# A change to a kernel

A Trainium2 kernel in raw Bass. Each change is traced through the code before it is run; then its result is given, and at the end why.

## The inputs

From the reference program:

~~~python
D_MODEL = 1024
BATCH = 1
SEQ = 512
DEPTH = 1
DEC_BATCH = 8
DEC_SEQ = 8
PAST_LEN = 4096
PAGE_SIZE = 128
D_MIX = D_MODEL
DN_HEADS = 4
DN_DK = 128
DN_DV = 128
DN_QK = DN_HEADS * DN_DK
DN_V = DN_HEADS * DN_DV
DN_CONV = 4
DN_CHUNK = 64
QKV_DIM = 2 * DN_QK + DN_V
SG_GROUPS = 4
SG_CH = (D_MIX - DN_V) // SG_GROUPS
SG_WIDTH = SG_GROUPS * SG_CH
SG_CHUNK = 128
P_IN = QKV_DIM + DN_V + 2 * DN_HEADS + 2 * SG_WIDTH
MEM_LEN = 256
MEM_HEADS = 4
MEM_HD = D_MODEL // MEM_HEADS
PEER_HEADS = 8
PEER_NKEYS = 128
PEER_NEXP = PEER_NKEYS * PEER_NKEYS
PEER_DKEY = 128
PEER_TOPK = 16
PEER_BLOCK = 128
EPS = 1e-6
kernel_name = 'hymba_deltanet_sgu_peer_step'
F32 = jnp.float32
~~~

The reference program's inputs, by name, type and shape:

~~~text
x_prompt: float32 [1, 512, 1024]
x_sample: float32 [8, 8, 1024]
state_delta: float32 [1, 8, 4, 128, 128]
state_conv: float32 [1, 8, 3, 1536]
cache_mem_k: float32 [1, 8, 256, 4, 256]
cache_mem_v: float32 [1, 8, 256, 4, 256]
mem_prompt: float32 [1, 256, 1024]
w_in: float32 [1, 1024, 3080]
conv_w: float32 [1, 4, 1536]
a_log: float32 [1, 4]
dt_bias: float32 [1, 4]
o_norm_g: float32 [1, 128]
sg_ln_g: float32 [1, 4, 128]
sg_ln_b: float32 [1, 4, 128]
sg_w: float32 [1, 4, 128, 128]
sg_b: float32 [1, 4, 128]
w_out: float32 [1, 1024, 1024]
norm_mix_g: float32 [1, 1024]
norm_mem_g: float32 [1, 1024]
mem_norm_g: float32 [1, 1024]
w_mq: float32 [1, 1024, 1024]
w_mk: float32 [1, 1024, 1024]
w_mv: float32 [1, 1024, 1024]
w_mo: float32 [1, 1024, 1024]
norm_ffn_g: float32 [1, 1024]
peer_wq: float32 [1, 1024, 1024]
peer_keys: float32 [1, 8, 2, 128, 64]
peer_u: float32 [1, 16384, 1024]
peer_v: float32 [1, 16384, 1024]
final_norm_g: float32 [1024]
~~~

## The kernel

This version passes the check below. Parts that the changes do not touch are left out, as marked.

~~~python
from contextlib import ExitStack
import numpy as np
import concourse.bass as bass
from concourse import mybir
F32 = mybir.dt.float32
F32R = mybir.dt.float32r
BF16 = mybir.dt.bfloat16
U32 = mybir.dt.uint32
ALU = mybir.AluOpType
ACT = mybir.ActivationFunctionType
AX = mybir.AxisListType.X
P = 128
D = 1024
KT = D // P
SEQ = 512
NB = 8
DS = 8
NS = NB * DS
NT = SEQ + NS
# ... lines 20 to 25 left out
NKEY = 128
# ... lines 27 to 31 left out
C_ID, C_INCL, C_STRICT, C_ONES, C_IOTA, C_LVL = 0, 128, 256, 384, 512, 640
# ... lines 33 to 70 left out
class Chain:
    def __init__(self, eng, sem):
        self.eng, self.sem, self.n = eng, sem, 0
# ... lines 74 to 80 left out
def norm_sums(pe, cst, sq, ps, n, squares, sums, bank=0):
# ... lines 82 to 87 left out
def norm_root(act, cst, ps, n, rstd, sums, roots, bank=0):
    act.wait_ge(sums, 1)
    act.activation(rstd[:, 0:n].rearrange("p (a n) -> p a n", a=2), ps[:, bank:bank + 2, 0:n // 2], ACT.Sqrt,
                   bias=cst[:, C_EPS:C_EPS + 1], scale=1.0 / D).then_inc(roots, 1)
# ... lines 92 to 108 left out
class SplitTiles:
    def __init__(self, nc, ctx, sem, name, first=None):
        sb = lambda n, s, dt=F32: ctx.enter_context(nc.sbuf_tensor(name + n, s, dt))
        self.raw = sb("w_raw", [P, 3, KT, P])
        if first is None:
            hi, lo = sb("w_hi", [P, 2, KT, P], F32R), sb("w_lo", [P, 2, KT, P], F32R)
            self.hi, self.lo = [hi[:, 0], hi[:, 1]], [lo[:, 0], lo[:, 1]]
        else:
            self.hi, self.lo = ([nc.alloc_sbuf_tensor_at(name + n, [P, KT, P], F32R, offset=first + i * 4 * D)[:, :, :]]
                                for i, n in enumerate(("w_hi0", "w_lo0")))
        self.loaded = [sem(f"{name}w_loaded{i}") for i in range(3)]
        self.high, self.low, self.used = sem(name + "w_high"), sem(name + "w_low"), sem(name + "w_used")
    def second(self, nc, ctx, name):
        for n, x in (("w_hi1", self.hi), ("w_lo1", self.lo)):
            x.append(ctx.enter_context(nc.sbuf_tensor(name + n, [P, KT, P], F32R))[:, :, :])
# ... lines 124 to 138 left out
    def products(self, pe, m, ps, slot, xhi, xlo, chunks=WHOLE, parts=None):
# ... lines 140 to 156 left out
def mixer_inputs(nc, io, sem, hT, cst, gains, rows, ps, cT, zT, vv, gate):
    with ExitStack() as ctx:
        def sb(name, shape, dt=F32):
            return ctx.enter_context(nc.sbuf_tensor("in_" + name, shape, dt))
# ... lines 161 to 166 left out
        pre = sb("pre", [P, 2, 3 + SEQ + NB * (3 + DS)])
# ... lines 168 to 172 left out
        tiles = SplitTiles(nc, ctx, sem, "in_")
        h_loaded, loaded = sem("in_h_loaded"), sem("in_loaded")
# ... lines 175 to 195 left out
        ident = cst[:, C_ID:C_ID + P]
        block = ctx.enter_context(nc.Block())
        @block.sync
        def _(sp):
            for k in range(KT):
                sp.dma_start(hT[:, k, :], io["xT"][:, k, :]).then_inc(h_loaded, 16)
# ... lines 202 to 222 left out
        def _(pe):
            pe.wait_ge(loaded, 96)
            norm_sums(pe, cst, nT, ps, NT, squares, sums)
            for i, (kind, x) in enumerate(ITEMS):
# ... lines 227 to 229 left out
                if kind == "ab":
# ... lines 231 to 235 left out
                elif kind == "tile":
                    tiles.products(pe, x, ps, slot, nhi, nlo, parts=low if x == 0 else None)
                elif kind == "l2":
# ... lines 239 to 243 left out
                else:
                    pe.wait_ge(taken, place["tile", GV + 3] + 1)
                    for a, (t0, n) in enumerate(TILES[2 * x:2 * x + 2]):
                        for g in range(4):
                            mm = pe.transpose(ps[0:n, 2 * slot + a, g * P:g * P + P], zT[:, g, t0:t0 + n], ident)
                    mm.then_inc(made, 1)
        @block.scalar
        def _(act):
            chain = Chain(act, act_seq)
            act.wait_ge(h_loaded, 16 * KT)
            norm_squares(act, hT, nT, squares)
# ... lines 255 to 265 left out
            for i, (kind, x) in enumerate(ITEMS):
                s = 2 * (i % 4)
                if kind == "tile":
# ... lines 269 to 274 left out
                if kind == "ab":
                    act.copy(gate[:, 0:4, :], ps[:, s, 0:32].rearrange("p (i c) -> p i c", c=8))
                    act.copy(gate[0:NS, 4, :], ps[0:NS, s, 32:40]).then_inc(taken, 1)
                elif kind == "l2":
# ... lines 279 to 282 left out
                elif kind == "turn":
# ... lines 284 to 286 left out
                elif x < QKV_TILES:
                    act.wait_ge(edges, x + 1)
                    act.copy(pre[:, x % 2, 3:3 + HALF], ps[:, s, 0:HALF])
                    act.copy(pre[:, x % 2, 3 + HALF:3 + SEQ], ps[:, s + 1, 0:SEQ - HALF])
                    act.copy(pre[:, x % 2, 3 + SEQ:].rearrange("p (b t) -> p b t", t=3 + DS)[:, :, 3:],
                             ps[:, s + 1, SEQ - HALF:HALF].rearrange("p (b t) -> p b t", t=DS)).then_inc(taken, 1)
# ... lines 293 to 296 left out
                if kind == "tile" and 1 <= x <= QKV_TILES:
# ... lines 298 to 309 left out
        def _(dve):
# ... lines 311 to 314 left out
            dve.wait_ge(h_loaded, 16 * KT)
            dve.wait_ge(loaded, 96)
            for b in range(2):
                dve.tensor_copy(pre[:, b, 3 + SEQ:].rearrange("p (b t) -> p b t", t=3 + DS)[:, :, 0:3],
                                stc[:, b]).then_inc(edges, 1)
            norm_scale(dve, chain, gains, G_MIX, hT, NT, rstd[:, 0], nT, roots, normed,
                       lambda k: split_input_low(dve, nT, nhi, nlo, high, low, k))
            for m in range(QKV_TILES):
                dve.wait_ge(taken, place["tile", m] + 1)
                pp = pre[:, m % 2, 0:3 + SEQ]
                sm = pre[:, m % 2, 3 + SEQ:].rearrange("p (b t) -> p b t", t=3 + DS)
                yp, ys = cT[:, m, 0:SEQ], cT[:, m, SEQ:].rearrange("p (b t) -> p b t", t=DS)
                dve.tensor_scalar(yp, pp[:, 0:SEQ], cw[:, m, 0:1], None, ALU.mult)
                chain.after(dve.tensor_scalar(ys, sm[:, :, 0:DS], cw[:, m, 0:1], None, ALU.mult))
                for j in range(1, CONV):
                    dve.scalar_tensor_tensor(out=yp, in0=pp[:, j:j + SEQ], scalar=cw[:, m, j:j + 1], in1=yp,
# ... lines 331 to 336 left out
                dve.tensor_copy(scn_p[:, m, :], pp[:, SEQ:SEQ + 3])
# ... lines 338 to 373 left out
def mixer_core(nc, io, sem, cst, gains, rows, ps, cT, zT, vv, gate, tiles, stored):
    NTILE = len(TILES)
    with ExitStack() as ctx:
        def sb(name, shape, dt=F32):
            return ctx.enter_context(nc.sbuf_tensor("dl_" + name, shape, dt))
# ... lines 379 to 404 left out
        S = sb("S", [P, 2, H, P])
# ... lines 406 to 434 left out
        ident = cst[:, C_ID:C_ID + P]
        colb = cst[:, C_COLB:C_COLB + NB * NS].rearrange("p (b t) -> p b t", b=NB)
        block = ctx.enter_context(nc.Block())
# ... lines 438 to 489 left out
        def _(pe):
            def prep_1(i):
# ... lines 492 to 505 left out
                for h in range(H):
                    mm = pe.transpose(ps[0:n, 5, h * P:h * P + P], cT[:, 8 + h, t0:t0 + n], ident)
                mm.then_inc(prep_v, 1)
            def prep_2(i):
# ... lines 510 to 512 left out
                for h in range(H):
                    k = cT[:, 4 + h, t0:t0 + n]
                    pe.matmul(ps[:, 1, h * n:h * n + n], gate[0:n, i, 4 + h:5 + h].broadcast_to([n, P]),
                              ident[0:n, 0:n], start=True, stop=True)
                    pe.matmul(ps[0:n, 3, h * n:h * n + n], k, k, start=True, stop=True)
                    pe.matmul(ps[0:n, 4, h * n:h * n + n], k, cT[:, h, t0:t0 + n], start=True, stop=True)
                    mm = pe.transpose(ps[0:n, 6, h * P:h * P + P], k, ident)
# ... lines 520 to 526 left out
            def x_step(j):
# ... lines 528 to 537 left out
                for h in range(H):
                    if l == 0:
                        mm = pe.transpose(ps[0:n, j % 2, h * n:h * n + n], Mb[0:n, j % 3, h, 0:n], ident[0:n, 0:n])
# ... lines 541 to 610 left out
            def sample_output(h):
# ... lines 612 to 615 left out
                for b in range(NB):
                    c = b * DS
                    mm = pe.matmul(ps[:, 5, h * NS + c:h * NS + c + DS], S0[:, h, b],
                                   cT[:, h, SEQ + c:SEQ + c + DS], start=False, stop=(b == NB - 1))
# ... lines 620 to 680 left out
        def _(act):
# ... lines 682 to 751 left out
            act.copy(cT[:, 8:12, SEQ:NT], ps[:, 5, 0:H * NS].rearrange("p (h n) -> p h n", h=H)).then_inc(os_out, 1)
# ... lines 753 to 760 left out
        def _(dve):
# ... lines 762 to 808 left out
            for j, (l, i) in enumerate(STEPS):
                n = TILES[i][1]
                if l == 0:
                    dve.wait_ge(x_mm, j + 1)
                    one = over(ident[0:n, 0:n], 1, H)
# ... lines 814 to 858 left out
            def key_mask(h):
                if h >= 2:
                    dve.wait_ge(ks_done, h - 1)
                dve.tensor_tensor(km[:, h % 2], over(cT[:, 4 + h, SEQ:NT], 1, NB), colb, ALU.mult).then_inc(km_ready, 1)
# ... lines 863 to 911 left out
def mixer_output(nc, io, sem, hT, ps, cT, tiles, stored):
    with ExitStack() as ctx:
        ohi = ctx.enter_context(nc.sbuf_tensor("ou_ohi", [P, KT, NT], F32R))
        olo = ctx.enter_context(nc.sbuf_tensor("ou_olo", [P, KT, NT], F32R))
        tiles.second(nc, ctx, "ou_")
        high, low, added = sem("ou_high"), sem("ou_low"), sem("ou_added")
        w = io["w_out"].rearrange("(k p) c -> p k c", p=P)
        block = ctx.enter_context(nc.Block())
# ... lines 920 to 943 left out
        def _(dve):
# ... lines 945 to 948 left out
            for m in range(KT):
                dve.wait_ge(tiles.used, m + 1)
                dve.tensor_tensor(in2(hT[:, m]), in2(hT[:, m]), pair(ps, m, NT), ALU.add).then_inc(added, 1)
def memory_attention(nc, io, sem, hT, cst, gains, ps):
    SCALE = float(2 * P) ** -0.5
    ident = cst[:, C_ID:C_ID + P]
# ... lines 955 to 958 left out
    with ExitStack() as ctx:
        def sb(name, shape, dt=F32):
            return ctx.enter_context(nc.sbuf_tensor("at_" + name, shape, dt))
# ... lines 962 to 964 left out
        slots = [cache[:, i] for i in range(5)] + [memT[:, :, :], mvT[:, :, :]]
        mkT = sb("mkT", [P, KT, MEM])
        mv = sb("mv", [P, 2, D])
# ... lines 968 to 978 left out
        tiles = SplitTiles(nc, ctx, sem, "at_")
# ... lines 980 to 988 left out
        scores, maxed, exped, scaled = sem("at_scores"), sem("at_maxed"), sem("at_exped"), sem("at_scaled")
        turned, turned_out, mixed = sem("at_turned"), sem("at_turned_out"), sem("at_mixed")
# ... lines 991 to 994 left out
        block = ctx.enter_context(nc.Block())
        @block.sync
        def _(sp):
            def load_tile(m):
                tiles.load(sp, m, weights[m // KT][:, :, (m % KT) * P:(m % KT + 1) * P])
            def load_cache(i):
# ... lines 1001 to 1006 left out
                if i < NB:
                    dst, src = slots[i % RING], io["cacheT"][i]
                else:
                    dst = slots[i % RING].rearrange("p k m -> p (k m)").rearrange("p (m d) -> p m d", m=2)
# ... lines 1011 to 1034 left out
        def _(pe):
# ... lines 1036 to 1043 left out
            def turn_values(half, bank):
                pe.wait_ge(taken, KT + 4 * half + 4)
                for i in range(2):
                    for k in range(4):
                        mm = pe.transpose(ps[:, bank + i, k * P:(k + 1) * P],
                                          mvT[:, 4 * half + k, i * P:(i + 1) * P], ident)
# ... lines 1050 to 1062 left out
            def score(i):
# ... lines 1064 to 1066 left out
                if i < LAST:
# ... lines 1068 to 1071 left out
                    mm.then_inc(scores, 1)
                    return
                for b in range(NB):
                    pe.wait_ge(qm_ready, b + 1)
                    pe.wait_ge(cache_loaded[b % RING], 16 * (b // RING + 1))
                    for h in range(4):
                        for e in range(2):
                            mm = pe.matmul(ps[0:n, h // 2, (h % 2) * MEM:(h % 2 + 1) * MEM], qm[:, b % 2, 2 * h + e],
                                           slots[b % RING][:, 2 * h + e, :], start=(b == 0 and h % 2 == 0 and e == 0),
                                           stop=(b == NB - 1 and e == 1), skip_group_check=True)
                    mm.then_inc(cache_used, 1)
            def turn(i):
                n = TILES[i][1]
                pe.wait_ge(scaled, i + 1)
                if i:
                    pe.wait_ge(turned_out, i)
                for j in range(8):
                    h, m = j // 2, j % 2
                    mm = pe.transpose(ps[:, 2 + j // 4, (j % 4) * P:(j % 4) * P + n],
                                      prob[0:n, i % 2, h, m * P:(m + 1) * P], ident[0:n, 0:n])
                mm.then_inc(turned, 1)
            def mix(i):
                pe.wait_ge(turned_out, i + 1)
# ... lines 1095 to 1104 left out
                for b in range(NB):
# ... lines 1106 to 1108 left out
                    vc = slots[s].rearrange("p k m -> p (k m)")
                    for h in range(4):
                        for m in range(2):
                            mm = pe.matmul(ps[0:NS, 4 + h // 2, (h % 2) * 256:(h % 2 + 1) * 256],
                                           qm[:, b % 2, 2 * h + m], vc[:, m * D + h * 256:m * D + (h + 1) * 256],
# ... lines 1114 to 1117 left out
                for j in range(8):
                    mm = pe.transpose(ps[:, 6 + j // 4, (j % 4) * P:(j % 4) * P + NS],
                                      mixed_s[:, j * P:(j + 1) * P], ident[0:NS, 0:NS])
# ... lines 1121 to 1134 left out
        def _(act):
# ... lines 1136 to 1142 left out
            for m in range(QUERY):
# ... lines 1144 to 1150 left out
                if m < KT:
                    act.activation(qT[:, m, :], hT[:, m, :], ACT.Square).then_inc(squares, 1)
# ... lines 1153 to 1159 left out
            def turn_out(i):
                n = TILES[i][1]
                act.wait_ge(turned, i + 1)
                if i >= 2:
                    act.wait_ge(mixed, i - 1)
                act.copy(probT[:, i % 2, :, 0:n].rearrange("p (a j) n -> p a j n", a=2),
                         ps[:, 2:4, :].rearrange("p a (j n) -> p a j n", j=4)[:, :, :, 0:n]).then_inc(turned_out, 1)
# ... lines 1167 to 1175 left out
            for i in range(len(TILES) + 2):
                if i < len(TILES):
                    n = TILES[i][1]
                    act.wait_ge(maxed, i + 1)
                    if i >= 2:
                        act.wait_ge(turned, i - 1)
# ... lines 1182 to 1193 left out
        def _(dve):
# ... lines 1195 to 1197 left out
            norm_scale(dve, chain, gains, G_MEM, hT, NT, rstd, qT, roots, normed)
# ... lines 1199 to 1218 left out
            for b in range(2):
                mask(b, qT[:, :, SEQ:NT])
            for i in range(len(TILES) + 2):
                if i == LAST:
                    for b in range(2, NB):
                        dve.wait_ge(cache_used, b - 1)
                        mask(b, qT[:, :, SEQ:NT])
                if i < len(TILES):
                    n = TILES[i][1]
                    s = small[0:n, i % 2]
                    if i < LAST:
                        dve.wait_ge(scores, i + 1)
# ... lines 1231 to 1240 left out
                                      ALU.mult).then_inc(scaled, 1)
                if i == LAST + 2:
                    dve.wait_ge(turned_out, LAST + 1)
                    for b in range(NB):
                        dve.wait_ge(cache_used, NB + b - 1)
                        mask(b, probT[:, LAST % 2, :, 0:NS])
                if i >= 2:
                    mix_low(i - 2)
            for m in range(KT):
                dve.wait_ge(tiles.used, QUERY + m + 1)
                dve.tensor_tensor(in2(hT[:, m]), in2(hT[:, m]), pair(ps, m, NT), ALU.add).then_inc(added, 1)
ND = 384
DT = ND // P
G0 = ND
NG = 2 * P
X0 = NT - NG
PICKS = PH * TOPK
SPICKS = PICKS // 2
# ... lines 1259 to 1272 stand in the diff
        self.gate = sb("gate", [P, NPICK])
        self.dot = sb("dot", [P, NPICK])
        self.act = sb("act", [P, NPICK])
        self.weight = sb("weight", [P, NPICK])
        self.landed = [sem(f"ga_landed{i}") for i in range(self.SLOTS)]
        self.dots, self.gelus, self.weights, self.summed = (sem("ga_dots"), sem("ga_gelus"), sem("ga_weights"),
                                                            sem("ga_summed"))
    def u(self, n):
        return self.slots[n % self.SLOTS][:, 0:D]
    def v(self, n):
        return self.slots[n % self.SLOTS][:, D:2 * D]
    def fetch(self, pool, io, n):
        if n >= self.SLOTS:
            pool.wait_ge(self.summed, n - self.SLOTS + 1)
        pool.indirect_dma_start(self.slots[n % self.SLOTS], None, io["uv"][:, :],
                                bass.IndirectOffsetOnAxis(ap=self.idx[:, n:n + 1], axis=0)
                                ).then_inc(self.landed[n % self.SLOTS], 16)
    def product(self, dve, n, x):
        dve.wait_ge(self.landed[n % self.SLOTS], 16 * (n // self.SLOTS + 1))
# ... lines 1292 to 1309 left out
def bank_pair(ps, b):
    return ps[:, b:b + 2, :].rearrange("p a n -> p (a n)")
def peer_scores(nc, io, sem, hT, cst, gains, ps, xhi, xlo, scores, gather):
    CHUNKS = 2 * DT + 3
    with ExitStack() as ctx:
        def sb(name, shape, dt=F32):
            return ctx.enter_context(nc.sbuf_tensor("ps_" + name, shape, dt))
        nT, qT = (gather.flat[:, i * KT * NT:(i + 1) * KT * NT].rearrange("p (k n) -> p k n", k=KT) for i in range(2))
        ghi = sb("ghi", [P, KT, NG], F32R)
        glo = sb("glo", [P, KT, NG], F32R)
        nS = sb("nS", [P, KT, P])
        qS = sb("qS", [P, PH, P])
        rstd = sb("rstd", [P, NT])
        tiles = SplitTiles(nc, ctx, sem, "ps_")
        kbd = sb("kbd", [P, PH, 2 * NKEY])
        squares, sums, roots, normed = sem("ps_squares"), sem("ps_sums"), sem("ps_roots"), sem("ps_normed")
        taken, low, g_high, g_low = sem("ps_taken"), sem("ps_low"), sem("ps_g_high"), sem("ps_g_low")
        keys_zero, keys_loaded = sem("ps_keys_zero"), sem("ps_keys_loaded")
# ... lines 1328 to 1335 stand in the diff
        def _(sp):
            w = io["peer_wq"].rearrange("(k p) c -> p k c", p=P)
            for m in range(KT):
                tiles.load(sp, m, w[:, :, m * P:(m + 1) * P])
                if m == 3:
# ... lines 1341 to 1348 stand in the diff
            pool.memset(qS[:, :, :], 0.0).then_inc(q_zero, 1)
            for m in range(KT):
                tiles.split_low(pool, m)
        @block.tensor
        def _(pe):
            norm_sums(pe, cst, nT, ps, NT, squares, sums)
            for m in range(KT):
                if m >= 4:
                    pe.wait_ge(taken, m - 3)
                pe.wait_ge(tiles.low, m + 1)
                for k in range(KT):
                    if m == 0:
                        pe.wait_ge(low, k + 1)
                        pe.wait_ge(g_low, k + 1)
                    for n, (w, x, g) in enumerate(((tiles.hi, xhi, ghi), (tiles.hi, xlo, glo), (tiles.lo, xhi, ghi))):
                        pe.matmul(ps[:, 2 * (m % 4), 0:X0], w[m % 2][:, k, :], x[:, k, 0:X0],
                                  start=(k == 0 and n == 0), stop=(k == KT - 1 and n == 2))
                        mm = pe.matmul(ps[:, 2 * (m % 4) + 1, 0:NG], w[m % 2][:, k, :], g[:, k, :],
# ... lines 1367 to 1386 left out
            for i in range(2):
                for k in range(KT):
                    mm = pe.transpose(ps[:, 4 + 2 * i + k // 4, (k % 4) * P:(k % 4 + 1) * P],
                                      nS[:, k, :] if i else nT[:, k, G0:G0 + P], ident)
                mm.then_inc(turned, 1)
            pe.wait_ge(turned_out, 2)
            for k in range(KT):
                mm = pe.transpose(ps[:, 6 + k // 4, (k % 4) * P:(k % 4 + 1) * P], hT[:, k, G0:G0 + P], ident)
            mm.then_inc(acc_ready, 1)
        @block.scalar
        def _(act):
            norm_squares(act, hT, nT, squares)
# ... lines 1399 to 1401 left out
            for k in range(KT):
                act.wait_ge(normed, k + 1)
                act.copy(xhi[:, k, :], nT[:, k, 0:ND]).then_inc(high, 1)
# ... lines 1405 to 1411 left out
            for c in range(CHUNKS):
                act.wait_ge(score_mm, c + 1)
                act.copy(scores[:, 8 * c:8 * c + 8, :].rearrange("p (a x) k -> p a (x k)", a=2),
                         ps[:, 2 * (c % 4):2 * (c % 4) + 2, :]).then_inc(score_out, 1)
        @block.vector
        def _(dve):
            chain = Chain(dve, dve_seq)
            def lows(k):
                dve.wait_ge(high, k + 1)
                dve.tensor_tensor(xlo[:, k, :], nT[:, k, 0:ND], xhi[:, k, :].bitcast(F32), ALU.subtract
# ... lines 1422 to 1425 left out
            norm_scale(dve, chain, gains, G_FFN, hT, NT, rstd, nT, roots, normed, lows)
            dve.wait_ge(normed, KT)
            dve.tensor_copy(nS[:, :, :].rearrange("p k (a n) -> p k a n", a=2), over(nT[:, :, SEQ:NT], 2, 2)
# ... lines 1429 to 1431 left out
            dve.tensor_copy(qS[:, 0:4, 0:NS], qT[:, 0:4, SEQ:NT])
            dve.tensor_copy(qS[:, 4:8, NS:P], qT[:, 4:8, SEQ:NT]).then_inc(q_doubled, 1)
            for i in range(2):
                dve.wait_ge(turned, i + 1)
                dve.tensor_copy(gather.x[:, i, :], bank_pair(ps, 4 + 2 * i)).then_inc(turned_out, 1)
FIRST_SPREAD = 85
PER_STEP = 3
QUADS = ND // 4
# ... lines 1440 to 1442 left out
SLOTS = 72
# ... lines 1444 to 1451 left out
class Firsts:
    def __init__(self, sem, scores):
        flat = scores[:, :, :].rearrange("p c k -> p (c k)")
        self.w = flat[:, 0:8 * ND].rearrange("p (s b t) -> p s b t", s=2, b=4)
        self.g = flat[:, 8 * ND:16 * ND].rearrange("p (s k b t) -> p s k b t", s=2, k=ND // 32, b=4)
        self.v = flat[:, 16 * ND:16 * ND + 2 * D].rearrange("p (e d) -> p e d", e=2)
        self.w_loaded = [sem(f"po_w_loaded{i}") for i in range(2)]
        self.g_loaded = [sem(f"po_g_loaded{i}") for i in range(2)]
        self.v_loaded = [sem(f"po_v_loaded{i}") for i in range(2)]
        self.h_stored = [sem(f"ex_h_stored{i}") for i in range(2)]
    def load_w(self, sp, io, q):
        for c in range(2):
            sp.wait_ge(self.h_stored[c], 16 * (q + 1))
# ... lines 1465 to 1468 left out
def peer_experts(nc, io, sem, cst, ps, xhi, xlo, scores, gather, output):
    NG_QUADS = 8
    with ExitStack() as ctx:
        def sb(name, shape, dt=F32):
            return ctx.enter_context(nc.sbuf_tensor("ex_" + name, shape, dt))
# ... lines 1474 to 1476 left out
        h = sb("h", [P, 2, 2, ND])
# ... lines 1478 to 1490 left out
        pickT = sb("pickT", [P, 3, ND])
        idle = sb("idle", [P, 2])
        s_flat = scores[:, :, :].rearrange("p c k -> p (c k)")
        spread = [s_flat[:, i * 32 * P:(i + 1) * 32 * P].rearrange("p (e t) -> p e t", t=32) for i in range(2)]
        l_flat = lookup[:, :, :].rearrange("p a j -> p (a j)")
        cand = l_flat[:, 0:PH * SLOTS].rearrange("p (h c) -> p h c", h=PH)
# ... lines 1497 to 1500 left out
        h_stored = output.h_stored
        seq, chosen, dropped, exps, gated = (sem("ex_seq"), sem("ex_chosen"), sem("ex_dropped"), sem("ex_exps"),
                                             sem("ex_gated"))
        turned, turned_out = sem("ex_turned"), sem("ex_turned_out")
# ... lines 1505 to 1507 left out
        ident = cst[:, C_ID:C_ID + P]
        block = ctx.enter_context(nc.Block())
        @block.sync
        def _(sp):
            for j in range(2):
                sp.dma_start(u[:, j], io["uT"][j]).then_inc(u_loaded[j], 16)
            for j in range(NKEY):
                if j + 2 < NKEY:
# ... lines 1516 to 1518 left out
            for c in range(2):
                sp.wait_ge(spread_stored[c], 16 * (ND // 64))
# ... lines 1521 to 1525 left out
        def _(pool):
# ... lines 1527 to 1533 left out
            for n in range(LOOP_PICKS + 4):
                before = n - gather.SLOTS
                step = 13 if before < 0 else pick_step(min(before + 2, LOOP_PICKS - 1)) + 1
                at.setdefault(min(step, NKEY), []).append(n)
            rest(0)
            rest(1)
            for j in range(NKEY + 1):
# ... lines 1541 to 1545 left out
                if j + 2 < NKEY and not 0 <= x < QUADS // PER_STEP:
                    rest(j + 2)
                for n in at.get(j, []):
# ... lines 1549 to 1552 left out
                    gather.fetch(pool, io, n)
        @block.scalar
        def _(act):
            def first(j):
# ... lines 1557 to 1577 left out
            first(0)
            first(1)
            for j in range(NKEY + 1):
                if j >= 1:
                    act.wait_ge(products, j)
                    c = (j - 1) // 2 % 2
                    if (j - 1) % 2 == 0 and j - 1 >= 4:
                        act.wait_ge(h_stored[c], 16 * ((j - 1) // 4))
                    act.activation(h[:, c, (j - 1) % 2], ps[:, (j - 1) % 2, 0:ND], ACT.Gelu_apprx_tanh
                                   ).then_inc(gelus, 1)
                if j + 2 < NKEY:
                    first(j + 2)
                if j % 2 == 0 and j:
                    act.wait_ge(gelus, j)
                    c = (j // 2 - 1) % 2
                    act.dma_start(io["acts"][(j - 2) // 4, :, 2 * c:2 * c + 2, :], h[:, c]).then_inc(h_stored[c], 16)
                if j == pick_step(0) - 1:
                    act.wait_ge(dropped, 1)
                    act.activation(gather.gate[:, :], gather.gate[:, :], ACT.Exp).then_inc(exps, 1)
# ... lines 1597 to 1612 left out
                for n in at.get(j, []):
                    gather.weigh(act, n)
        @block.tensor
        def _(pe):
# ... lines 1617 to 1624 left out
            for j in range(NKEY):
                if j == FIRST_SPREAD:
                    pe.wait_ge(gated, 2)
                    for t in range(DT):
                        if t >= 2:
                            pe.wait_ge(turned_out, t - 1)
                        for q in range(3):
                            mm = pe.transpose(ps[:, 2 + t % 2, q * P:(q + 1) * P], picks[:, t, q, :], ident)
                        mm.then_inc(turned, 1)
                    pe.wait_ge(turned_out, DT)
# ... lines 1635 to 1637 left out
                for k in range(KT):
                    for n, (w, x) in enumerate(((uhi, xhi), (uhi, xlo), (ulo, xhi))):
                        mm = pe.matmul(ps[:, j % 2, 0:ND], w[:, j % 3, k, :], x[:, k, :],
# ... lines 1641 to 1647 left out
        def _(dve):
# ... lines 1649 to 1661 left out
            def pick(n):
                gather.product(dve, n, x3)
                if n >= 2:
                    gather.add(dve, n - 2, acc)
            def select(row, nh, drop, out, between):
                s = scores[:, row:row + 2 * nh, :]
# ... lines 1668 to 1687 left out
                dve.memset(cand[:, 0:nh, 65:SLOTS], LOWEST)
# ... lines 1689 to 1736 left out
            def list_rows(c0, n):
                dve.scalar_tensor_tensor(out=gather.idx[:, c0:c0 + n], in0=gpick[:, 0, 0:n], scalar=float(NKEY),
                                         in1=gpick[:, 1, 0:n], op0=ALU.mult, op1=ALU.add).then_inc(chosen, 1)
            select(16 * DT, PH, heads(gather.gate[:, 0:PICKS]), gpick, nothing)
            list_rows(0, PICKS)
            dve.wait_ge(chosen, 1)
            select(16 * DT + 16, PH // 2, heads(gather.gate[:, PICKS:NPICK]), gpick, nothing)
# ... lines 1744 to 1750 left out
            def between(t, i):
                if t == 0 and i == 0:
                    g = heads(gather.gate[:, :])
# ... lines 1754 to 1767 left out
                              ALU.mult).then_inc(gated, 1)
            for n in range(EARLY - 2, EARLY):
                pick(n)
            for t in range(DT):
                dve.wait_ge(turned, t + 1)
                dve.tensor_copy(pickT[:, :, t * P:(t + 1) * P],
                                ps[:, 2 + t % 2, 0:3 * P].rearrange("p (q t) -> p q t", q=3)).then_inc(turned_out, 1)
            dve.wait_ge(turned_out, DT)
            for q in range(QUADS):
                if q >= 3:
                    dve.wait_ge(spread_mm, q - 2)
                dve.tensor_tensor(hot[q % 3][:, 0], over(iota, 1, 4), last(pickT[:, 0, 4 * q:4 * q + 4].unsqueeze(2), P),
                                  ALU.is_equal)
                dve.tensor_tensor(hot[q % 3][:, 1], over(iota, 1, 4), last(pickT[:, 1, 4 * q:4 * q + 4].unsqueeze(2), P),
                                  ALU.is_equal).then_inc(hots, 1)
                if q % PER_STEP == PER_STEP - 1:
                    pick(EARLY + q // PER_STEP)
            for n in range(LOOP_PICKS - LATE, LOOP_PICKS):
# ... lines 1786 to 1794 stand in the diff
        v_late = sb("v", [P, 2, D])
        v_pairs = [first.v, v_late]
        v = lambda e: v_pairs[e // 2 % 2][:, e % 2]
        vhi = sb("vhi", [P, 4, D], F32R)
# ... lines 1799 to 1812 stand in the diff
        squares, roots, inverse, normed, stored = (sem("po_squares"), sem("po_roots"), sem("po_inverse"),
                                                   sem("po_normed"), sem("po_stored"))
        ident = cst[:, C_ID:C_ID + P]
        block = ctx.enter_context(nc.Block())
        v_dram = io["peer_v"].rearrange("(p e) d -> p e d", p=P)
        TAIL = NPICK - LOOP_PICKS
        pick_of = [None] * NKEY
        for n in range(TAIL):
            pick_of[4 * (n // 3) + n % 3] = LOOP_PICKS + n
        ADD_H = 16
        DONE3 = next(e for e in range(NKEY) if pick_of[e] == PICKS + 2) + 2
        ORDER = [3, 0, 1, 2, 4]
        out_of = lambda i: y3[:, :] if i == 0 else v(i - 1)
        src_of = lambda i: bank_pair(ps, 2 * ORDER[i] if ORDER[i] < 3 else 6)
        size_of = lambda i: NS if i == 4 else P
        @block.sync
        def _(sp):
            def load_v(m):
                if m >= 4:
                    sp.wait_ge(v_low, m - 2)
                sp.dma_start(v_pairs[m // 2 % 2][:, :, :], v_dram[:, m:m + 2, :]).then_inc(v_loaded[m // 2 % 2], 16)
            def load_w(q):
                if q >= 2:
                    sp.wait_ge(w_low, q - 1)
                first.load_w(sp, io, q)
                first.load_g(sp, io, q)
# ... lines 1839 to 1851 stand in the diff
                    load_v(e + 4)
                if e % 4 == 0 and e // 4 + 2 < GROUPS:
                    load_w(e // 4 + 2)
            for i in range(5):
                t0, n = ORDER[i] * P, size_of(i)
                sp.wait_ge(normed, i + 1)
                sp.dma_start(io["y"][t0:t0 + n, :], out_of(i)[0:n, :]).then_inc(stored, 16)
            sp.wait_ge(stored, 16 * 5)
        @block.gpsimd
        def _(pool):
            pool.wait_ge(v_high, 1)
            for n in range(LOOP_PICKS + 4, NPICK):
                gather.fetch(pool, io, n)
        def root(act, i):
            n = size_of(i)
            if i == 0:
                act.wait_ge(gather.summed, PICKS)
            else:
                act.wait_ge(whole, i)
            act.activation(out_of(i)[0:n, :], src_of(i)[0:n, :], ACT.Square,
                           accum_out=stat[0:n, 0, i:i + 1]).then_inc(squares, 1)
            act.wait_ge(squares, i + 1)
            act.activation(stat[0:n, 1, i:i + 1], stat[0:n, 0, i:i + 1], ACT.Sqrt, bias=cst[0:n, C_EPS:C_EPS + 1],
                           scale=1.0 / D).then_inc(roots, 1)
        @block.scalar
        def _(act):
            def high(e):
                act.wait_ge(v_loaded[e // 2 % 2], 16 * (e // 4 + 1))
                if e >= 4:
                    act.wait_ge(products, e - 3)
                act.copy(vhi[:, e % 4], v(e)).then_inc(v_high, 1)
            def first_w(q):
                act.wait_ge(weighted, q + 1)
                if q >= 2:
                    act.wait_ge(products, 4 * q - 4)
                act.copy(whi[:, q % 2], w[:, q % 2]).then_inc(w_high, 1)
            high(0)
            first_w(0)
            high(1)
            high(2)
            for e in range(NKEY):
                if e + 3 < NKEY:
                    high(e + 3)
                if e % 4 == 1 and e // 4 + 1 < GROUPS:
                    first_w(e // 4 + 1)
                if e and pick_of[e - 1] is not None:
                    gather.weigh(act, pick_of[e - 1])
                if e == DONE3 + 2:
                    root(act, 0)
            for i in range(1, 5):
                root(act, i)
        @block.tensor
        def _(pe):
            for e in range(NKEY):
                s = e // 4 % 2
                pe.wait_ge(v_low, e + 1)
                pe.wait_ge(w_low, e // 4 + 1)
                for t in range(DT):
                    for n, (x, y) in enumerate(((whi, vhi), (whi, vlo), (wlo, vhi))):
                        for a in range(2):
                            mm = pe.matmul(ps[:, 2 * t + a, :], x[:, s, e % 4, t * P:(t + 1) * P],
                                           y[:, e % 4, a * 512:(a + 1) * 512], start=(e == 0 and n == 0),
                                           stop=(e == NKEY - 1 and n == 2), skip_group_check=True)
                    if e == NKEY - 1:
                        mm.then_inc(whole, 1)
# ... lines 1917 to 1926 stand in the diff
            for a in range(2):
# ... lines 1928 to 1934 stand in the diff
        def _(dve):
            def weigh(q):
                s = q % 2
                dve.wait_ge(hg_loaded[s], 16 * (q // 2 + 1))
                dve.wait_ge(gg_loaded[s], 16 * (q // 2 + 1))
                x = w[:, s].rearrange("p b (k t) -> p b k t", t=32)
                dve.tensor_tensor(x, x, g_sb[:, s].rearrange("p k b t -> p b k t"), ALU.mult).then_inc(weighted, 1)
            def rest_w(q):
                dve.wait_ge(w_high, q + 1)
                dve.tensor_tensor(wlo[:, q % 2], w[:, q % 2], whi[:, q % 2].bitcast(F32), ALU.subtract
                                  ).then_inc(w_low, 1)
            def rest(e):
                dve.wait_ge(v_high, e + 1)
                dve.tensor_tensor(vlo[:, e % 4], v(e), vhi[:, e % 4].bitcast(F32), ALU.subtract
                                  ).then_inc(v_low, 1)
            def target(n):
                return bank_pair(ps, 6) if n < PICKS else acc_s[:, :]
            def scale(i):
# ... lines 1953 to 1956 left out
                dve.scalar_tensor_tensor(out=out_of(i)[0:n, :], in0=src_of(i)[0:n, :], scalar=stat[0:n, 2, i:i + 1],
                                         in1=gain[0:n, :], op0=ALU.mult, op1=ALU.mult).then_inc(normed, 1)
# ... lines 1959 to 1963 left out
            for e in range(NKEY):
                if e % 4 == 0 and e // 4 + 1 < GROUPS:
                    weigh(e // 4 + 1)
                if e + 3 < NKEY:
# ... lines 1968 to 1971 left out
                if n is not None:
                    gather.product(dve, n, gather.x[:, 0 if n < PICKS else 1, :])
                    if n >= LOOP_PICKS + 2:
                        gather.add(dve, n - 2, target(n - 2))
                if e == DONE3 + 4:
                    dve.wait_ge(gain_loaded, 16)
                    scale(0)
            for n in range(NPICK - 2, NPICK):
                gather.add(dve, n, target(n))
            for i in range(1, 5):
                scale(i)
def build(nc, io):
    with ExitStack() as ctx:
        def sb(name, shape, dt=F32):
            return ctx.enter_context(nc.sbuf_tensor(name, shape, dt))
        held = []
        def sem(name):
            held.append(nc.alloc_semaphore(name=name))
            return held[-1]
# ... lines 1991 to 1993 left out
            nc.all_engine_barrier()
        ps = ctx.enter_context(nc.psum_tensor("ps", [P, 8, 512], F32))
        hT = sb("hT", [P, KT, NT])
        cst = sb("cst", [P, C_N])
        gains = sb("gains", [P, G_N])
        with ExitStack() as mixer:
            rows = mixer.enter_context(nc.sbuf_tensor("rows", [P, R_N], F32))
            cT = mixer.enter_context(nc.sbuf_tensor("cT", [P, 16, NT], F32))
            zT = mixer.enter_context(nc.sbuf_tensor("zT", [P, H, NT], F32))
            v_place = -(-nc.sbuf_base // 32) * 32
            vv = mixer.enter_context(nc.sbuf_tensor("vv", [P, 5, 512], F32))
            gate = mixer.enter_context(nc.sbuf_tensor("gate", [P, 5, 8], F32))
            mixer_inputs(nc, io, sem, hT, cst, gains, rows, ps, cT, zT, vv, gate)
            tiles = SplitTiles(nc, mixer, sem, "ou_", v_place)
            stored = sem("dl_stored")
            mixer_core(nc, io, sem, cst, gains, rows, ps, cT, zT, vv, gate, tiles, stored)
            mixer_output(nc, io, sem, hT, ps, cT, tiles, stored)
        free_semaphores()
# ... lines 2012 to 2018 stand in the diff
                xlo = dense.enter_context(nc.sbuf_tensor("xlo", [P, KT, ND], F32R))
# ... lines 2020 to 2026 stand in the diff
def token_major(a):
    return np.ascontiguousarray(a.transpose(2, 1, 0).reshape(a.shape[2], -1))
def layouts(x):
    g = lambda a: np.asarray(a).reshape(-1, P).T
    return {
        "xT": feature_major(np.concatenate([np.asarray(x["x_prompt"]).reshape(SEQ, D),
                                            np.asarray(x["x_sample"]).reshape(NS, D)])),
        "consts": constant_table(),
        "gains": np.ascontiguousarray(np.concatenate(
            [g(x[k]) for k in ("norm_mix_g", "norm_mem_g", "mem_norm_g", "norm_ffn_g", "final_norm_g", "o_norm_g")], 1)),
        "rows": np.concatenate([np.asarray(x[k]).reshape(-1) for k in
                                ("a_log", "dt_bias", "sg_ln_g", "sg_ln_b", "sg_b")]),
        "w_in": np.asarray(x["w_in"])[0],
        "w_out": np.asarray(x["w_out"])[0],
        "conv_w": np.ascontiguousarray(np.asarray(x["conv_w"])[0].T.reshape(QKV_TILES, P, CONV).transpose(1, 0, 2)),
        "state_conv": np.ascontiguousarray(np.asarray(x["state_conv"])[0].transpose(2, 0, 1)
                                           .reshape(QKV_TILES, P, NB, 3).transpose(1, 0, 2, 3)),
        "sg_wT": np.ascontiguousarray(np.asarray(x["sg_w"])[0].transpose(0, 2, 1)),
        "state_delta": np.asarray(x["state_delta"])[0],
        "memT": feature_major(np.asarray(x["mem_prompt"])[0]),
        **{k: np.asarray(x[k])[0] for k in ("w_mq", "w_mk", "w_mv", "w_mo")},
        "cacheT": np.ascontiguousarray(np.asarray(x["cache_mem_k"])[0].reshape(NB, MEM, KT, P).transpose(0, 3, 2, 1)),
        "cache_v": np.ascontiguousarray(np.asarray(x["cache_mem_v"])[0].reshape(NB, 2, P, D).transpose(0, 2, 1, 3)),
        "peer_wq": np.asarray(x["peer_wq"])[0],
        "keysT": np.ascontiguousarray(np.asarray(x["peer_keys"])[0].transpose(1, 3, 0, 2).reshape(P, PH, NKEY)),
        "uT": np.ascontiguousarray(np.asarray(x["peer_u"])[0].reshape(NKEY, NKEY, KT, P).transpose(1, 3, 2, 0)),
        "peer_v": np.asarray(x["peer_v"])[0],
        "uv": np.concatenate([np.asarray(x["peer_u"])[0], np.asarray(x["peer_v"])[0]], 1),
        "final_g": np.asarray(x["final_norm_g"]),
    }
OUTPUTS = {
    "y": (NT, D), "delta_prompt": (P, H, P), "conv_prompt": (P, QKV_TILES, 3), "mem_k": (P, KT, MEM),
    "mem_v": (P, 2, D), "delta_sample": (P, H, NB, P), "conv_sample": (P, QKV_TILES, NB, 3), "vrows": (NS, 512),
}
def make(nc, x):
    arrays = layouts(x)
    io = {n: nc.dram_tensor("in_" + n, list(a.shape), F32, kind="ExternalInput").ap() for n, a in arrays.items()}
# ... lines 2064 to 2070 stand in the diff
    import concourse.bacc as bacc
    from concourse.bass_utils import run_bass_kernel_spmd
    nc = bacc.Bacc("TRN2", target_bir_lowering=False, num_devices=1)
    arrays = make(nc, inputs)
    r = run_bass_kernel_spmd(nc, [arrays], core_ids=[0]).results[0]
    o = {n: np.asarray(r["out_" + n]) for n in OUTPUTS}
    y = o["y"]
    rows_of = lambda a: a.transpose(2, 1, 0).reshape(a.shape[2], -1)
    return (
        y[:SEQ].reshape(1, SEQ, D),
        y[SEQ:].reshape(NB, DS, D),
        np.ascontiguousarray(o["delta_prompt"].transpose(1, 0, 2))[None, None],
        np.ascontiguousarray(rows_of(o["conv_prompt"])).reshape(1, 1, 3, -1),
        np.ascontiguousarray(token_major(o["mem_k"])).reshape(1, 1, MEM, 4, 256),
        np.ascontiguousarray(o["mem_v"].transpose(1, 0, 2)).reshape(1, 1, MEM, 4, 256),
        np.ascontiguousarray(o["delta_sample"].transpose(2, 1, 0, 3))[None],
        np.ascontiguousarray(o["conv_sample"].transpose(2, 3, 1, 0)).reshape(1, NB, 3, -1),
        o["vrows"].reshape(1, NB, DS, 512),
    )
~~~

## The check

Each version is built for the chip and then run in the instruction-level simulator with its race detector on. The run must end, and the outputs must be finite and agree with the reference within bounds. A version can fail by a data race, a semaphore race, a deadlock, NaN or inf, wrong values, a read of memory that it has not written, or a refusal by the build. The simulator fills memory that was never written with NaN and refuses most reads of bytes that still belong to an earlier tile. The race detector takes semaphore waits and drains, with what follows from them, as order. Queue order serves between TensorE's matmuls and transposes, except in the row-tile case below; on another engine it does not order a compute instruction's write after an earlier compute instruction's read, whatever the distance. It also counts as data races, when nothing orders them, two engines on one PSUM bank and 32-partition quadrant, reads included; two matmuls from different row tiles of one tiling mode into one bank and quadrant; and two Pool instructions in which different Q7 cores both read or both write the same 16 partitions, the cores being counted from each operand's start partition. A wait on an engine's compute instruction covers its earlier compute instructions. Most reads of SBUF or PSUM bytes last written under another tensor's name are refused, padding included.

## Change 1, to the kernel above

~~~diff
--- before.py
+++ after.py
@@ -1259,14 +1259,11 @@
 NPICK = PICKS + SPICKS
 LOWEST = -3.0e38
 class Gather:
-    FIXED = 5
-    SLOTS = 7
-    def __init__(self, nc, ctx, sem, hT):
+    SLOTS = 5
+    def __init__(self, nc, ctx, sem):
         sb = lambda n, s, dt=F32: ctx.enter_context(nc.sbuf_tensor("ga_" + n, s, dt))
-        self.ring = sb("ring", [P, self.FIXED, 2 * D])
-        h_flat = hT[:, :, :].rearrange("p k n -> p (k n)")
-        self.slots = [self.ring[:, i] for i in range(self.FIXED)] + \
-                     [h_flat[:, i * 2 * D:(i + 1) * 2 * D] for i in range(self.SLOTS - self.FIXED)]
+        self.ring = sb("ring", [P, self.SLOTS, 2 * D])
+        self.slots = [self.ring[:, i] for i in range(self.SLOTS)]
         self.flat = self.ring[:, :, :].rearrange("p a b -> p (a b)")
         self.x = sb("x", [P, 2, D])
         self.idx = sb("idx", [P, NPICK], U32)
@@ -1328,8 +1325,7 @@
         score_mm, score_out, high, dve_seq = (sem("ps_score_mm"), sem("ps_score_out"), sem("ps_high"),
                                               sem("ps_dve_seq"))
         doubled, q_zero, q_doubled = sem("ps_doubled"), sem("ps_q_zero"), sem("ps_q_doubled")
-        turned, turned_out, acc_ready, saved = (sem("ps_turned"), sem("ps_turned_out"), sem("ps_acc_ready"),
-                                                sem("ps_saved"))
+        turned, turned_out, acc_ready = sem("ps_turned"), sem("ps_turned_out"), sem("ps_acc_ready")
         ident = cst[:, C_ID:C_ID + P]
         block = ctx.enter_context(nc.Block())
         @block.sync
@@ -1341,8 +1337,6 @@
                     sp.wait_ge(keys_zero, 1)
                     sp.dma_start(kbd[0:64, :, 0:NKEY], io["keysT"][0:64]).then_inc(keys_loaded, 16)
                     sp.dma_start(kbd[64:P, :, NKEY:2 * NKEY], io["keysT"][64:P]).then_inc(keys_loaded, 16)
-            sp.dma_start(io["saved"], hT[:, :, :]).then_inc(saved, 16)
-            sp.wait_ge(saved, 16)
         @block.gpsimd
         def _(pool):
             pool.memset(kbd[:, :, :], 0.0).then_inc(keys_zero, 1)
@@ -1786,9 +1780,8 @@
                 pick(n)
             for n in range(LOOP_PICKS - 2, LOOP_PICKS):
                 gather.add(dve, n, acc)
-def peer_output(nc, io, sem, cst, ps, scores, gather, first):
+def peer_output(nc, io, sem, hT, cst, ps, scores, gather, first):
     GROUPS = NKEY // 4
-    HC = ND + NS
     with ExitStack() as ctx:
         def sb(name, shape, dt=F32):
             return ctx.enter_context(nc.sbuf_tensor("po_" + name, shape, dt))
@@ -1799,14 +1792,13 @@
         vlo = sb("vlo", [P, 4, D], F32R)
         w, g_sb = first.w, first.g
         whi = sb("whi", [P, 2, 4, ND], F32R)
-        hC = sb("hC", [P, KT, HC])
+        y3 = sb("y3", [P, D])
+        gain = sb("gain", [P, D])
         wlo = sb("wlo", [P, 2, 4, ND], F32R)
         acc_s = sb("acc_s", [P, D])
-        gain = sb("gain", [P, D])
-        y3 = sb("y3", [P, D])
         stat = sb("stat", [P, 3, 5])
         v_loaded, hg_loaded, gg_loaded = first.v_loaded, first.w_loaded, first.g_loaded
-        h_loaded, gain_loaded = sem("po_h_loaded"), sem("po_gain_loaded")
+        gain_loaded = sem("po_gain_loaded")
         v_high, v_low, weighted, w_high, w_low = (sem("po_v_high"), sem("po_v_low"), sem("po_weighted"),
                                                   sem("po_w_high"), sem("po_w_low"))
         products, whole = sem("po_products"), sem("po_whole")
@@ -1839,13 +1831,6 @@
             load_v(2)
             load_w(1)
             for e in range(NKEY):
-                if e == 1:
-                    for c in range(2):
-                        sp.wait_ge(first.h_stored[c], 16 * (NKEY // 4))
-                if e in (1, 3, 5, 7):
-                    k = e - 1
-                    sp.dma_start(hC[:, k:k + 2, 0:ND], io["saved"][:, k:k + 2, 0:ND]).then_inc(h_loaded, 16)
-                    sp.dma_start(hC[:, k:k + 2, ND:HC], io["saved"][:, k:k + 2, SEQ:NT]).then_inc(h_loaded, 16)
                 if e == 19:
                     sp.dma_start(gain[:, :], io["final_g"].partition_broadcast(P)).then_inc(gain_loaded, 16)
                 if e % 2 == 0 and e + 4 < NKEY:
@@ -1917,10 +1902,9 @@
                 if e < NKEY - 1:
                     mm.then_inc(products, 1)
                 if e == ADD_H:
-                    pe.wait_ge(h_loaded, 16 * 8)
                     for t in range(DT):
                         for k in range(KT):
-                            pe.matmul(ps[:, 2 * t + k // 4, (k % 4) * P:(k % 4 + 1) * P], hC[:, k, t * P:(t + 1) * P],
+                            pe.matmul(ps[:, 2 * t + k // 4, (k % 4) * P:(k % 4 + 1) * P], hT[:, k, t * P:(t + 1) * P],
                                       ident, start=False, stop=False, skip_group_check=True)
             pe.wait_ge(gather.summed, NPICK)
             pe.wait_ge(normed, 1)
@@ -1928,7 +1912,7 @@
                 pe.matmul(ps[0:NS, 6 + a, :], cst[:, C_FOLD:C_FOLD + NS], acc_s[:, a * 512:(a + 1) * 512],
                           start=True, stop=False, skip_group_check=True)
                 for k in range(4):
-                    mm = pe.matmul(ps[0:NS, 6 + a, k * P:(k + 1) * P], hC[:, 4 * a + k, ND:HC], ident,
+                    mm = pe.matmul(ps[0:NS, 6 + a, k * P:(k + 1) * P], hT[:, 4 * a + k, SEQ:NT], ident,
                                    start=False, stop=True, skip_group_check=True)
             mm.then_inc(whole, 1)
         @block.vector
@@ -2012,7 +1996,7 @@
         memory_attention(nc, io, sem, hT, cst, gains, ps)
         free_semaphores()
         with ExitStack() as peer:
-            gather = Gather(nc, peer, sem, hT)
+            gather = Gather(nc, peer, sem)
             scores = peer.enter_context(nc.sbuf_tensor("scores", [P, 16 * DT + 24, NKEY], F32))
             with ExitStack() as dense:
                 xhi = dense.enter_context(nc.sbuf_tensor("xhi", [P, KT, ND], F32R))
@@ -2020,7 +2004,7 @@
                 first = Firsts(sem, scores)
                 peer_scores(nc, io, sem, hT, cst, gains, ps, xhi, xlo, scores, gather)
                 peer_experts(nc, io, sem, cst, ps, xhi, xlo, scores, gather, first)
-            peer_output(nc, io, sem, cst, ps, scores, gather, first)
+            peer_output(nc, io, sem, hT, cst, ps, scores, gather, first)
 def feature_major(a):
     a = np.asarray(a)
     return np.ascontiguousarray(a.T.reshape(-1, P, a.shape[0]).transpose(1, 0, 2))
@@ -2064,7 +2048,6 @@
     io |= {n: nc.dram_tensor("out_" + n, list(s), F32, kind="ExternalOutput").ap() for n, s in OUTPUTS.items()}
     io["acts"] = nc.dram_tensor("acts", [NKEY // 4, P, 4, ND], F32, kind="Internal").ap()
     io["gates"] = nc.dram_tensor("gates", [ND // 32, P, P, 32], F32, kind="Internal").ap()
-    io["saved"] = nc.dram_tensor("saved", [P, KT, NT], F32, kind="Internal").ap()
     build(nc, io)
     return {"in_" + n: a for n, a in arrays.items()}
 def kernel(**inputs):
~~~

### Trace

1. The diff, in order.
 - `Gather`: `SLOTS` goes from 7 to 5, `ga_ring` stays `[P, 5, 2*D]`, and the two slots laid over `hT` go.
 - `peer_scores`: semaphore `saved`, the store of `hT` to `io["saved"]` and its wait go.
 - `peer_output`: takes `hT`; `hC` `[P, 8, 448]` and `h_loaded` go; `y3` and `gain` now stand between `whi` and `wlo`.
 - Its sync block: the two waits for `first.h_stored[c]` at `16 * (NKEY // 4)` and the eight loads of `hC` go.
 - Its tensor block: the wait for `h_loaded` goes; `hC` operands become `hT[:, k, t*P:(t+1)*P]` and `hT[:, 4*a+k, SEQ:NT]`.
 - `build` passes `hT` on, and `make` drops `io["saved"]`.

2. Can the ring of five lose a row? `fetch` waits `self.summed, n - self.SLOTS + 1`. Trip n=0..4 has no wait; n=5 reuses slot 0 after `summed >= 1`, so pick 0 is added; n=191 uses slot 1 after `summed >= 187`, so pick 186 is added. `product` waits `landed[n % 5]` at 16*(n//5+1): 16 for n=4, 32 for n=5, 624 for n=191. Each slot has one DMA in flight, so no partial counts mix. Closed by the wait in `fetch`.

3. Can five slots stall the queues? In the expert loop the issue step follows `pick_step(min(before + 2, ...)) + 1`, with `before = n - 5`. Pick 2's product precedes `gather.add` of pick 0, which gives `summed` 1, so fetch 5 stands one step after what it needs. Late on, fetch n waits on pick n-3's step. For pick EARLY+s in the spread, quads 3s..3s+2 are already in `hots`, so with one pick a step the tensor queue can finish step 85+s, beyond the fetch step of about 85+s-2. The body of `pick_step` is left out, but no printed line closes a cycle. The last fetch there, LOOP_PICKS+3, needs `summed >= LOOP_PICKS - 1`, and the two closing adds bring LOOP_PICKS.

4. The tail in `peer_output`: fetch LOOP_PICKS+4 needs LOOP_PICKS sums, already reached. Fetch LOOP_PICKS+5 needs LOOP_PICKS+1, given by the add made with product LOOP_PICKS+2. Fetch 191 needs 187, given with product 188. No product waits on a later add.

5. Does `flat` still hold `nT` and `qT`? It has 5*2048 = 10240 elements; 2*8*576 = 9216 are used. It fits, as the ring was never larger.

6. Is `hT` intact at `ADD_H`? The last printed writer is the `added` line at the end of `memory_attention`. With `h_flat` gone, no gather writes it, and `peer_experts` does not receive it. The removed `hC` held columns 0:384 and 512:576. The new reads are t*P for t=0..2, thus 0:384, and `SEQ:NT`, thus 512:576. Shapes are `[128,128]` and `[128,64]` against `ident`, fp32 both, legal for the tensor engine. Values agree, and no DMA has to be awaited. `ExitStack` of the outer `build` keeps `hT` allocated.

7. The removed waits on `h_stored`: did they only serve the loads from `saved`? DRAM `saved` has no connection with that semaphore. What increments it is `act.dma_start(io["acts"][...], h[:, c]).then_inc(h_stored[c], 16)`, a DMA that reads SBUF tensor `ex_h`. Trips: j=2 gives `h_stored[0]`=16, j=4 gives `h_stored[1]`=16, j=126 and j=128 bring each to 512. Within the experts the last wait on each is `16 * ((j - 1) // 4)` at j-1=124 and 126, which is 16*31 = 496. So the 32nd store of each half can be in flight when the experts' tensors are freed. The DMA semaphore at full count is what shows that a transfer is done, per the Trainium skill's DMA page; the end of the issuing queue does not.

8. Which bytes does `ex_h` hold? Let B be the address after `scores`. `xhi` and `xlo` take 2 * 12288 = 24576. The three lines before `h` are left out; the uses require `u` with two parts of `[KT, P]` (8192 bytes) and `uhi`, `ulo` indexed `j % 3` (12288 each), 32768 in all. If those are exactly the three lines, `h` begins at B+57344 and is 2*2*384*4 = 6144 bytes, to B+63488. Half 0 ends at B+60416.

9. What lies there in `peer_output`? `v_late` 8192, `vhi` 16384, `vlo` 16384, `whi` 12288: B+53248. Before, `hC` of 8*448*4 = 14336 bytes ran from B+53248 to B+67584, covering all of `h`, and its first load stood behind the two removed waits. This accounts for those waits. After, `y3` is B+53248..57344, `gain` B+57344..61440, `wlo` B+61440..73728. So `gain` covers all of half 0 and the start of half 1, and `wlo[:, 0]` covers the last 2048 bytes of half 1.

10. Is the write of `wlo[:, 0]` ordered after the store of half 1 by another route? `rest_w(0)` waits `w_high` 1, from `first_w(0)`, which waits `weighted` 1, from `weigh(0)`, which waits `hg_loaded[0]` 16, from `load_w(0)`, whose wait is `h_stored[c] >= 16 * (q + 1)` = 16. That covers the first store, not the 32nd. The wait for 512 comes only with `load_w(31)`, issued at e=116. The block's end orders engines; no printed line waits there for the DMA.

11. And `gain`? Its load is issued at e=19. The last `load_w` before is q=6 at e=16, so the sync queue knows `h_stored >= 112`. The DMA write of `gain` and the last reads of `h` are likewise unordered. `y3` ends at B+57344 and misses `h`.

12. Could left-out lines order them? The end of the experts' sync block is partly left out. A full wait there would make both the per-q waits in `load_w` and the removed waits idle, which speaks against one, without proof.

13. Space: `hC` goes with nothing added, so the total falls. `turned, turned_out, acc_ready` unpacks three of three, and no printed line still names `saved` or `hC`, nor does one in `peer_output` name `h_loaded`.

14. Weighing: values, slot counts and `hT` close. What stays open is the write-after-read between the final stores of `ex_h` and the first `wlo` write, then the `gain` load. The forecast is a data race in SBUF, met at `rest_w(0)`; the doubt is in the left-out allocations and the left-out end of the experts' sync block.

Verdict before the run: it fails with a data race (chance of passing: 24 in 100).

### Result

The version failed with a data race.

~~~text
RaceCondition: Single-core race (core 0)
WRITE(po_wlo) without proper synchronization with prior op READ(ex_h) that updates ex_h_stored0 to 512, but this WRITE only waited on ex_h_stored0 >= 496 since its last clear or decrement (37 increments before that are not counted). The prior op is SDMA packets on HWDGE queue of Activation (qActDynamicHW) engines 0,1,2,3,4,5,6,7,8,9,10,11,12,13,14,15 (#74 on engine 0).
Prior Instruction I-10099 : ACT DMACopy wait:S[ex_gelus]>=126 out=[dt.float32@acts_set+6094848:[[1536, 128], [1, 768]]] in=[dt.float32@ex_h_set:[[1536, 128], [1, 768]]] queue=qActDynamicHW mode=Copy oob_is_err=True cce_op=AluOpType.bypass single_packet=False ant_dge_precooked=True  update:S[ex_h_stored0]+=16
Current Instruction I-19801 : DVE TensorTensor wait:S[po_w_high]>=1 out=[dt.float32r@po_wlo_set:[[3072, 128], [1, 1536]]] in=[dt.float32@scores_set:[[9216, 128], [1, 1536]], dt.float32@po_whi_set:[[3072, 128], [1, 1536]]] op=AluOpType.subtract  update:S[po_w_low]++1
~~~

## Trying a fix

Steps 7 and 10 found it: `ex_h_stored0` stands at 496 when `po_wlo` is written, the half-0 store needs 512. Half 0, not half 1, meets `wlo`, likely through left-out allocations. `rest_w(0)` must await both halves; `gain` and `y3` follow through `w_low` and `v_low`.

~~~diff
--- before.py
+++ after.py
@@ -1925,4 +1925,7 @@
                 dve.tensor_tensor(x, x, g_sb[:, s].rearrange("p k b t -> p b k t"), ALU.mult).then_inc(weighted, 1)
             def rest_w(q):
+                if q == 0:
+                    for c in range(2):
+                        dve.wait_ge(first.h_stored[c], 16 * (NKEY // 4))
                 dve.wait_ge(w_high, q + 1)
                 dve.tensor_tensor(wlo[:, q % 2], w[:, q % 2], whi[:, q % 2].bitcast(F32), ALU.subtract
~~~

Both counts reach 512 from stores already issued, so the waits can end. The vector queue then writes `wlo` after them. The `gain` load at e=19 follows `load_w(6)`, which waits `w_low` 5, and `y3` is written after `high` has waited on `products`, which rest on `v_low`. No space is added. The remaining risk is a second overlap that the shifted layout brings and this race hid. Chance of passing: 88 in 100.

The patched version passed the check.

The pass confirms that 512 on both `h_stored` before `rest_w(0)` suffices; the patched version was not run on a chip. It cures the fault and gives up the overlap of the last stores with the first `wlo` write and with what stands behind it on the vector queue. The try's "stands at 496" is false as worded: the message says that the write had waited only for at least 496, and the count itself may have been higher. "Half 0, not half 1" is false: half 1 begins where half 0 ends, past B+61440, and so meets `wlo` too. The guess at left-out allocations was marked likely. The printed `w_low` waits also order `gain` and `y3`.

## Why change 1 failed

The deciding rule, from the check's message and the Trainium skill's DMA page: the full completion count shows that a transfer has finished reading `ex_h`; a lower count does not.

Before the change `hC` lay over those bytes, its loads stood behind the two waits for `16 * (NKEY // 4)`, and `wlo` stood above `hC`. A chip has the same missing order and could store wrong `acts`; not run.

The trace in hindsight. The forecast was right. Step 7 decided it, with 496 against 512, and step 10 followed the write to `rest_w(0)`, though for half 1. Step 9 is false in its placement: "`gain` covers all of half 0 and the start of half 1". The message has `wlo[:, 0]`, from B+61440 by the printed order, meeting half 0, so half 0 reaches past B+61440, not to B+60416. The cause is step 8's guess over left-out lines, "`u` with two parts"; three parts would put `h` at B+61440, likely but not printed. Step 11's race on `gain` rests on the same guess, and no run shows it. The failing run settles step 12's doubt: no unseen wait covered the last store. Step 3 leaned on the left-out `pick_step`; the patched version passed, so the five slots did not stall.

To carry over. When a buffer is removed together with semaphore waits before its loads, check which freed tensor's DMAs those waits covered, and which buffer now takes its bytes. An engine's write to those bytes is ordered when it comes after the full completion count of those DMAs, waited for directly or through another wait that rests on it.
